# A change to a kernel

A Trainium2 kernel in Tile. Each change is traced through the code before it is run; then its result is given, and at the end why.

## The inputs

From the reference program:

~~~python
D_MODEL = 1024
BATCH = 1
SEQ = 1024
DEPTH = 2
N_MIXERS = 2
N_RWKV_LAYERS = (DEPTH + N_MIXERS - 1) // N_MIXERS
N_DIFF_LAYERS = DEPTH // N_MIXERS
NORM_EPS = 1e-6
RW_HEAD = 64
RW_HEADS = D_MODEL // RW_HEAD
RW_WIDTH = RW_HEADS * RW_HEAD
RW_N_PROJ = 4
RW_N_MIX = 6
DECAY_LORA = max(32, int(round(1.8 * D_MODEL ** 0.5 / 32)) * 32)
ICLR_LORA = max(32, int(round(1.8 * D_MODEL ** 0.5 / 32)) * 32)
GN_EPS = 64e-5
DA_HEADS = 8
DA_QK_DIM = D_MODEL // DA_HEADS // 2
DA_V_DIM = 2 * DA_QK_DIM
DA_WIDTH = DA_HEADS * DA_V_DIM
DA_SUBLN_EPS = 1e-5
ROPE_THETA = 10000.0
Q_BLOCK = 128
PLE_DIM = 256
kernel_name = 'rwkv7_diffattn_interleaved_trunk'
_drawn_inputs = setup_inputs
def setup_inputs(seed: int = 0) -> dict:
    key = jax.random.key(seed)
    ks = iter(jax.random.split(key, 40))
    nrm = lambda shape, s: jax.random.normal(next(ks), shape, jnp.float32) * s
    NA, NB, D, C = N_RWKV_LAYERS, N_DIFF_LAYERS, D_MODEL, RW_WIDTH
    lin = jnp.linspace(0.0, 1.0, C, dtype=jnp.float32)
    return {
        'x': nrm((BATCH, SEQ, D), 1.0),
        'p': nrm((DEPTH, BATCH, SEQ, PLE_DIM), 1.0),
        'rw_norm': 1.0 + nrm((NA, D), 0.05),
        'rw_mu': jax.random.uniform(next(ks), (NA, RW_N_MIX, D), jnp.float32),
        'rw_w_in': nrm((NA, D, RW_N_PROJ * C), D ** -0.5),
        'rw_w0': (-7.0 + 5.0 * lin ** 0.85 + 0.5)[None, :] + nrm((NA, C), 0.1),
        'rw_w1': nrm((NA, D, DECAY_LORA), D ** -0.5),
        'rw_w2': nrm((NA, DECAY_LORA, C), 0.1 * DECAY_LORA ** -0.5),
        'rw_a0': nrm((NA, C), 0.1),
        'rw_a1': nrm((NA, D, ICLR_LORA), D ** -0.5),
        'rw_a2': nrm((NA, ICLR_LORA, C), 0.3 * ICLR_LORA ** -0.5),
        'rw_k_k': 0.85 + nrm((NA, C), 0.05),
        'rw_k_a': 1.0 + nrm((NA, C), 0.05),
        'rw_r_k': nrm((NA, RW_HEADS, RW_HEAD), 0.1),
        'rw_ln_w': 1.0 + nrm((NA, C), 0.05),
        'rw_ln_b': nrm((NA, C), 0.02),
        'rw_w_out': nrm((NA, C, D), C ** -0.5),
        'da_norm': 1.0 + nrm((NB, D), 0.05),
        'da_w_in': nrm((NB, D, 4 * DA_HEADS * DA_QK_DIM + 2 * DA_WIDTH), D ** -0.5),
        'da_lq1': nrm((NB, DA_QK_DIM), 0.1),
        'da_lk1': nrm((NB, DA_QK_DIM), 0.1),
        'da_lq2': nrm((NB, DA_QK_DIM), 0.1),
        'da_lk2': nrm((NB, DA_QK_DIM), 0.1),
        'da_subln': 1.0 + nrm((NB, DA_V_DIM), 0.05),
        'da_w_out': nrm((NB, DA_WIDTH, D), DA_WIDTH ** -0.5),
        'pe_norm': 1.0 + nrm((DEPTH, D), 0.05),
        'pe_w_gate': nrm((DEPTH, D, D), D ** -0.5),
        'pe_w_proj': nrm((DEPTH, PLE_DIM, D), PLE_DIM ** -0.5),
        'final_norm': 1.0 + nrm((D,), 0.05),
    }
def setup_inputs(seed=0):
    import zlib
    import numpy as np
    out = dict(_drawn_inputs(seed))
    spreads = {}
    factors = {'rw_w1': 8.0,
     'rw_w2': 8.0,
     'rw_a0': 3.151,
     'rw_k_k': 3.187,
     'rw_ln_w': 2.747,
     'rw_ln_b': 5.623,
     'da_lq1': 8.0,
     'da_lk1': 8.0,
     'da_lq2': 6.653,
     'da_lk2': 8.0,
     'da_subln': 3.692,
     'pe_norm': 4.604}
    for name, (base, spread) in spreads.items():
        noise = np.random.default_rng([zlib.crc32(name.encode()), seed]).standard_normal(out[name].shape)
        drawn = base * np.exp(spread * noise) if base else spread * noise
        out[name] = __import__('jax').numpy.asarray(drawn.astype(out[name].dtype))
    for name, factor in factors.items():
        out[name] = (out[name] * factor).astype(out[name].dtype)
    return out
~~~

## The kernel

This version passes the check below. Parts that the changes do not touch are left out, as marked.

~~~python
import math
from contextlib import ExitStack
import numpy as np
import concourse.bass as bass
import concourse.tile as tile
from concourse import bass_utils, mybir
from concourse.masks import make_identity
from concourse._compat import with_exitstack
F32 = mybir.dt.float32
F32R = mybir.dt.float32r
BF16 = mybir.dt.bfloat16
I32 = mybir.dt.int32
# ... lines 13 to 15 left out
PSUM = bass.MemoryType.PSUM
DRAM = bass.MemoryType.DRAM
P = 128
D = 1024
SEQ = 1024
KT = D // P
NT = SEQ // P
L = 64
NCH = SEQ // L
LI = 0.8 - 0.6 * math.exp(-0.3)
NEG = -1.0e30
VEC = ["rw_norm", "mu0", "mu1", "mu2", "mu3", "mu4", "mu5", "a0", "k_k", "k_a", "r_k",
# ... lines 28 to 30 left out
def trunk(ctx: ExitStack, tc: tile.TileContext, A, out, stop=None):
    nc = tc.nc
    V, S, G, T = nc.vector, nc.scalar, nc.gpsimd, nc.tensor
    cp = ctx.enter_context(tc.tile_pool(name="const", bufs=1, reuse_waits="tile"))
    dp = ctx.enter_context(tc.tile_pool(name="scratch", bufs=1, space=DRAM))
# ... lines 36 to 39 left out
    vec = {n: vecs[:, i] for i, n in enumerate(VEC)}
    pp_d = [dp.tile([SEQ, D], F32, name=f"pp_d{i}") for i in range(2)]
# ... lines 42 to 44 left out
    sg_d = dp.tile([KT, P, SEQ], F32, name="sg_d")
    def rsqrt(y, a, t):
        V.tensor_scalar(out=y.bitcast(I32), in0=a.bitcast(I32), scalar1=1, scalar2=None,
                        op0=ALU.arith_shift_right)
        V.tensor_scalar(out=y.bitcast(I32), in0=y.bitcast(I32), scalar1=-1.0,
                        scalar2=float(0x5F3759DF), op0=ALU.mult, op1=ALU.add)
        for _ in range(3):
# ... lines 52 to 55 left out
        V.tensor_scalar(out=ms, in0=ss, scalar1=1.0 / n, scalar2=eps, op0=ALU.mult, op1=ALU.add)
    def split(hi, lo, src, lo_eng=None):
        S.activation(hi, src, AF.Copy)
        (lo_eng or G).tensor_tensor(out=lo, in0=src, in1=hi.bitcast(F32), op=ALU.subtract)
    def mm3(ps, ah, al, bh, bl, start, stop):
        T.matmul(ps, lhsT=ah, rhs=bh, start=start, stop=False)
        T.matmul(ps, lhsT=ah, rhs=bl, start=False, stop=False)
        T.matmul(ps, lhsT=al, rhs=bh, start=False, stop=stop)
    alt = [0]
    def copy_alt(o, i):
        alt[0] ^= 1
        if alt[0]:
            S.copy(o, i)
        else:
            V.tensor_copy(out=o, in_=i)
    plast = cp.tile([P, KT, NCH], F32, name="plast")
    ssn = cp.tile([P, NT, 16], F32, name="ssn")
    rn = cp.tile([P, NCH, 2, 4], F32, name="rn")
    bon = cp.tile([P, NT, 16], F32, name="bon")
    HC = NCH // 2
    XB = 16
    NB = lambda nm, **k: tc.tile_pool(name=nm, bufs=1, reuse_waits="tile", **k)
    NP = lambda nm: tc.tile_pool(name=nm, bufs=1, space=PSUM, reuse_waits="tile")
    def ple_load(ly, mk):
        ph, wh = [], []
        for kt in range(2):
            for lst, src, nm in ((ph, A["pT"], "p"), (wh, A["pwp"], "wp")):
                r = mk(f"{nm}{ly}{kt}", F32)
                nc.sync.dma_start(out=r, in_=src[ly, :, kt])
                h, lo = mk(f"{nm}h{ly}{kt}", F32R), mk(f"{nm}l{ly}{kt}", F32R)
# ... lines 86 to 104 stand in the diff
        cA = ab.tile([P, 6, KT], F32, name="cA")
        cB = ab.tile([P, 6, KT], F32, name="cB")
        for g in range(6):
            G.tensor_tensor(out=cB[:, g], in0=vec[f"mu{g}"], in1=vec["rw_norm"], op=ALU.mult)
            G.tensor_tensor(out=cA[:, g], in0=vec["rw_norm"], in1=cB[:, g], op=ALU.subtract)
        ha0 = ab.tile([P, KT], F32, name="ha0")
        G.tensor_scalar(out=ha0, in0=vec["a0"], scalar1=0.5, scalar2=None, op0=ALU.mult)
        hka = ab.tile([P, KT], F32, name="hka")
        G.tensor_scalar(out=hka, in0=vec["k_a"], scalar1=0.5, scalar2=None, op0=ALU.mult)
        hka1 = ab.tile([P, KT], F32, name="hka1")
        G.tensor_scalar(out=hka1, in0=vec["k_a"], scalar1=-0.5, scalar2=1.0, op0=ALU.mult, op1=ALU.add)
        half = lambda hf: slice(hf * 512, hf * 512 + 512)
        def xslot(nm, n=512):
# ... lines 118 to 124 left out
        def make_xm(g, kt, hf):
            h, lo = xslot(f"xm{g}_{kt}_{hf}")
            t = ab.tile([P, 512], F32, tag="xmt", name=f"xmt{g}_{kt}_{hf}", bufs=3)
            hc = hT[:, kt, hf * 512 + 1:hf * 512 + 513]
            if kt % 2:
                V.tensor_scalar(out=t, in0=hc, scalar1=cA[:, g, kt:kt + 1], scalar2=None, op0=ALU.mult)
            else:
                S.activation(t, hc, AF.Copy, scale=cA[:, g, kt:kt + 1])
            V.scalar_tensor_tensor(out=t, in0=hT[:, kt, half(hf)], scalar=cB[:, g, kt:kt + 1], in1=t,
                                   op0=ALU.mult, op1=ALU.add)
            split(h, lo, t, V if kt % 3 == 1 else G)
# ... lines 136 to 138 left out
        def wload(nm, src):
            r = wraw(nm + "r")
            nc.sync.dma_start(out=r, in_=src)
            h, lo = wpair(nm)
            split(h, lo, r)
            return h, lo
        def dense_T(g, src, xm, ev, nxt, tick=lambda: None):
            new = [None, None]
            for jp in range(KT // 2):
                w = [wload(f"w{g}_{2 * jp + q}", src[2 * jp + q].rearrange("p k c -> p (k c)")) for q in range(2)]
                for hf in range(2):
                    for q in range(2):
                        ps = pp.tile([P, 512], F32, tag="mm", name=f"d{g}{2 * jp + q}{hf}", bufs=4)
                        for kt in range(KT):
                            cs = slice(kt * P, (kt + 1) * P)
                            mm3(ps, w[q][0][:, cs], w[q][1][:, cs], *xm[hf][kt], kt == 0, kt == KT - 1)
                        ev(2 * jp + q, hf, ps)
                        tick()
                    if nxt is not None and jp == KT // 2 - 1:
                        new[hf] = make_half(nxt, hf)
            return new
        tri = ab.tile([P, P], F32, name="tri")
        with NB("pl") as pl:
            ss0 = pl.tile([P, NT], F32, name="ss0")
            ms0 = pl.tile([P, NT], F32, name="ms0")
            rs0 = pl.tile([P, NT], F32, name="rs0")
            t0 = pl.tile([P, NT], F32, name="t0")
            def xload(i):
                xt = pl.tile([P, D], F32, tag="x", name=f"x{i}", bufs=4)
                nc.sync.dma_start(out=xt, in_=A["x"][i * P:(i + 1) * P, :])
                return xt
            def xnorm(ts, xs):
                xn = []
                for i, xt in zip(ts, xs):
                    n = pl.tile([P, D], F32, tag="xn", name=f"xn{i}", bufs=3)
                    S.activation(n, xt, AF.Square, accum_out=ss0[:, i:i + 1])
                    xn.append(n)
# ... lines 176 to 178 left out
                for i, xt, n in zip(ts, xs, xn):
                    V.tensor_scalar(out=n, in0=xt, scalar1=rs0[:, i:i + 1], scalar2=None, op0=ALU.mult)
                    for hf in range(2):
                        ps = pp.tile([P, 4, P], F32, tag="tr", name=f"xtr{i}_{hf}", bufs=2)
# ... lines 183 to 185 left out
                        copy_alt(hT[:, hf * 4:hf * 4 + 4, 1 + i * P:1 + (i + 1) * P], ps)
            hs = [[], []]
            def hsplit(hf):
                for kt in range(KT):
# ... lines 190 to 196 stand in the diff
            xnorm((1,), xs[1:2])
            for i in (2, 4, 6):
                for t in (2 * i - 4, 2 * i - 3) if i == 2 else ():
                    ple_proj(pp, 0, t, pw, pst)
# ... lines 201 to 203 left out
                for t in (i, i + 1):
                    ple_proj(pp, 0, t, pw, pst)
            wa = wraw("wa").rearrange("p (k c) -> p k c", c=P)
            nc.sync.dma_start(out=wa, in_=A["wa"])
            nc.sync.dma_start(out=tri, in_=A["tri"])
            lws = []
            for nm, cf in (("c", cA), ("p", cB)):
                t = wraw("lw" + nm).rearrange("p (k c) -> p k c", c=P)
                for g in range(2):
                    gs = slice(g * L, g * L + L)
                    V.tensor_tensor(out=t[:, :, gs], in0=wa[:, :, gs],
                                    in1=cf[:, 4 + g].unsqueeze(2).to_broadcast([P, KT, L]), op=ALU.mult)
                h, lo = wpair("lws" + nm)
                split(h, lo, t.rearrange("p k c -> p (k c)"))
                lws.append((h, lo))
            hsplit(1)
        with NB("cpool") as cpl:
            C = cpl.tile([P, KT, NCH, L + 1], F32, name="C")
# ... lines 222 to 224 left out
            nc.sync.dma_start(out=a2[L:P], in_=A["a2"])
            with NB("lo") as lw:
# ... lines 227 to 230 left out
                def lora(hf):
                    ps = pp.tile([P, 512], F32, tag="aux", name=f"hid{hf}", bufs=2)
                    for kt in range(KT):
                        cs = slice(kt * P, (kt + 1) * P)
                        h, lo = hs[hf][kt]
# ... lines 236 to 249 left out
                        ps = pp.tile([P, 4, 2, L], F32, tag="tr", name=f"cs{i}{hf}", bufs=2)
# ... lines 251 to 265 left out
            with NB("kr") as a3:
                def tmp(nm):
                    return a3.tile([P, HC, L], F32, tag="tmp", name=nm, bufs=6)
                def ev_k(j, hf, ps):
# ... lines 270 to 295 left out
                    sq = tmp(f"kks{j}{hf}")
                    S.activation(sq, kk, AF.Square)
                    pt = pp.tile([P, 8, L], F32, tag="tr", name=f"kst{j}{hf}", bufs=2)
# ... lines 299 to 320 left out
                xm = dense_T(0, A["wT"][0], xm, ev_r, 2)
        tip_cm = tc.tile_pool(name="tip", bufs=1, reuse_waits="tile", side="right")
        tip = tip_cm.__enter__()
        tis = [tip.tile([P, 32, L], F32, name=f"ti{q}") for q in range(4)]
        with NB("iv") as iv:
            def inv4(tag, nm):
                return iv.tile([P, 32, 32], F32, tag=tag, name=nm, bufs=1)
            def inv_steps():
                for q in range(4):
                    nq = iv.tile([P, 4, 2, 4, L], F32, tag="nq", name=f"nq{q}", bufs=1)
                    for cc in range(4):
# ... lines 332 to 334 left out
                        for t, src in ((bb, kb_d), (kk, kkr_d)):
                            for st in range(2):
                                js = slice(4 * st, 4 * st + 4)
                                nc.sync.dma_start(out=t[:, js], in_=src[js, :, c, st].rearrange("j p l -> p j l"))
                        for h in range(2):
# ... lines 340 to 344 left out
                                    T.matmul(pb[o:o + 64, p_], lhsT=bb[hs_, 4 * st + p_], rhs=kk[hs_, 4 * st + p_],
                                             start=True, stop=True)
                            V.tensor_tensor(out=nq[:, cc, h], in0=pb,
# ... lines 348 to 353 stand in the diff
                            r0 = 64 * st + 32 * b
                            V.transpose(nb[r0:r0 + 32],
                                        nqf[r0:r0 + 32, :, 32 * b:32 * b + 32].rearrange("p h t -> p t h"))
                        yield
# ... lines 358 to 364 left out
                    for j in range(31):
                        w, n = j + 1, 31 - j
                        tv = tm[:, 0:n * w].rearrange("p (n w) -> p n w", w=w)
                        V.tensor_tensor(out=tv, in0=tb[:, j:j + 1, 0:w].to_broadcast([P, n, w]),
                                        in1=nb[:, j + 1:32, j:j + 1].to_broadcast([P, n, w]), op=ALU.mult)
                        V.tensor_tensor(out=tb[:, j + 1:32, 0:w], in0=tb[:, j + 1:32, 0:w], in1=tv, op=ALU.add)
                        if j % 4 == 3:
                            yield
                    ea = inv4("ea", f"ea{q}")
                    V.transpose(ea.rearrange("p h s -> p s h"), tb.rearrange("p t s -> p s t"))
                    for st in range(2):
                        for b in (1, 0):
                            r0 = 64 * st + 32 * b
# ... lines 378 to 383 stand in the diff
                        for st in range(2):
                            o = 64 * st
                            pg = pp.tile([P, 16, 32], F32, tag="tr", name=f"pg{q}{hf}{st}", bufs=2)
# ... lines 387 to 389 left out
                            S.copy(gt[o + 32:o + 64, hs_], pg[o + 32:o + 64])
                        yield
                        for st in range(2):
                            o = 64 * st
                            po = pp.tile([P, 16, 32], F32, tag="tr", name=f"po{q}{hf}{st}", bufs=2)
                            for x in range(16):
                                T.matmul(po[o:o + 32, x], lhsT=gt[o + 32:o + 64, hf * 16 + x],
                                         rhs=ti[o + 32:o + 64, hf * 16 + x, 32:64], start=True, stop=True)
                            S.copy(ti[o:o + 32, hs_, 32:64], po[o:o + 32])
                        yield
            bg = inv_steps()
            def tick(n=1):
                for _ in range(n):
                    next(bg, None)
            def ev_g(j, hf, ps):
                e = ab.tile([P, 512], F32, tag="xmt", name=f"ge{j}{hf}", bufs=3)
# ... lines 406 to 412 stand in the diff
                for i in range(NT):
                    x_ = xm[i // 4]
                    ts_ = slice((i % 4) * P, (i % 4 + 1) * P)
                    ps = pp.tile([P, 512], F32, tag="mm", name=f"v{q}{i}", bufs=4)[:, 0:256]
                    for kt in range(KT):
                        cs = slice((kt % 4) * 256, (kt % 4) * 256 + 256)
                        mm3(ps, x_[kt][0][:, ts_], x_[kt][1][:, ts_], wv[kt // 4][0][:, cs], wv[kt // 4][1][:, cs],
                            kt == 0, kt == KT - 1)
                    st = ab.tile([P, 512], F32, tag="xmt", name=f"vst{q}{i}", bufs=3)[:, 0:256]
                    copy_alt(st, ps)
                    nc.sync.dma_start(out=v_d[i * P:(i + 1) * P, q * 256:(q + 1) * 256], in_=st)
# ... lines 424 to 435 stand in the diff
        for st in range(2):
            s_ = co.tile([P, 4, P], F32, name=f"state{st}")
            G.memset(s_, 0.0)
            state.append(s_)
        rks = co.tile([P, KT, 2], F32, name="rks")
        G.memset(rks, 0.0)
        for h in range(2):
            hs = slice(h * 64, h * 64 + 64)
            G.tensor_copy(out=rks[hs, :, h], in_=vec["r_k"][hs])
        lnw = d.tile([P, D], F32, name="lnw")
        nc.sync.dma_start(out=lnw, in_=A["lnw"].to_broadcast([P, D]))
        kview = lambda t: t.rearrange("p (k t) -> p k t", t=P)
        dt_ = lambda tag, nm, bufs=1, dt=F32: d.tile([P, D], dt, tag=tag, name=nm, bufs=bufs)
        units = {}
        def stage1(st, c):
            px = st
            j0 = 4 * st
            u = f"{st}_{c}"
            kkr = co.tile([P, 4, P], F32, tag="kkr", name="kkr" + u, bufs=NU)
            kb = co.tile([P, 4, P], F32, tag="kb", name="kb" + u, bufs=2)
            oc = slice((1 - px) * L, (1 - px) * L + L)
            kbn = co.tile([P, 4, P], F32, tag="kbn", name="kbn" + u, bufs=NU)
            m = co.tile([P, 2, 4, P], F32, tag="m", name="m" + u, bufs=NU)
            units[st, c] = (kkr, kbn, m)
            def load():
# ... lines 461 to 472 left out
            def turn():
                kbp = co.tile([P, 4, P], F32, tag="kbp", name="kbp" + u, bufs=1)
                G.tensor_tensor(out=kbp, in0=kb, in1=plast[:, j0:j0 + 4, c:c + 1].to_broadcast([P, 4, P]),
                                op=ALU.mult)
                pt = pp.tile([P, 4, P], F32, tag="t", name="kbt" + u, bufs=2)
                for p_ in range(4):
                    T.transpose(pt[:, p_], kbp[:, p_], ident)
                S.copy(kbn, pt)
            def mh(h):
                hs = slice(h * 64, h * 64 + 64)
# ... lines 483 to 488 left out
        def chain_x(st, c):
# ... lines 490 to 506 left out
            if c < NCH - 1:
                spl = co.tile([P, 4, L], F32, tag="spl", name="spl" + u, bufs=2)
                for h in range(2):
                    hs = slice(h * 64, h * 64 + 64)
# ... lines 511 to 515 left out
        def chain_u(st, c):
            xs_, ys_, vu, px_, spl, x = ctx_c[st]
            ti = tis[c // 4]
            pu = pp.tile([P, 4, 2, L], F32, tag="us", name=f"u{st}_{c}", bufs=2)
# ... lines 520 to 523 left out
            V.tensor_tensor(out=vu[xs_], in0=pu[xs_],
                            in1=rn[xs_, c].rearrange("p h j -> p j h").unsqueeze(3).to_broadcast([64, 4, 2, L]),
                            op=ALU.mult)
        def chain_s(st, c):
# ... lines 528 to 531 left out
            if c < NCH - 1:
                pS = pp.tile([P, 4, L], F32, tag="us", name=f"s{st}_{c}", bufs=2)
                for h in range(2):
                    hs = slice(h * 64, h * 64 + 64)
                    for p_ in range(4):
                        T.matmul(pS[hs, p_], lhsT=kbn[:, p_, hs], rhs=vu[:, p_, h], start=True, stop=True)
                    V.tensor_tensor(out=state[st][hs, :, hs], in0=pS[hs], in1=spl[hs], op=ALU.add)
            for p_ in range(4):
                for h in range(2):
                    T.matmul(px_[ys_, p_, h], lhsT=m[:, h, p_, rc], rhs=vu[:, p_, h],
                             start=False, stop=True, skip_group_check=True)
            po = (c % 2) * 64
            S.copy(D1[c // 2]["y"][po:po + 64, st * 512:st * 512 + 512], px_[ys_].rearrange("p j h l -> p (j h l)"))
# ... lines 545 to 551 stand in the diff
            split(h, lo, r, V)
            wo.append((h, lo))
        def d1_pieces(i):
            w = D1[i]
            rows = slice(i * P, (i + 1) * P)
            y = w["y"]
            def load():
                w["v"] = dt_("vn", f"vn{i}")
                nc.sync.dma_start(out=w["v"], in_=v_d[rows, :])
                w["sg"] = kview(dt_("sg", f"sg{i}"))
                nc.sync.dma_start(out=w["sg"], in_=sg_d[:, :, rows].rearrange("j p t -> p j t"))
                w["x"] = dt_("xr", f"xr{i}")
                nc.sync.dma_start(out=w["x"], in_=A["x"][rows, :])
            def norm():
# ... lines 566 to 569 left out
                V.tensor_tensor(out=y3, in0=y3, in1=st[:, 0].unsqueeze(2).to_broadcast([P, 16, L]), op=ALU.add)
                sq = dt_("sq", f"ysq{i}")
                S.activation(sq, y, AF.Square)
                w["st"], w["sq"] = st, sq
            def norm2():
                st, sq, vn = w["st"], w["sq"], w["v"]
                y3 = y.rearrange("p (h l) -> p h l", l=L)
                V.tensor_reduce(out=st[:, 1], in_=sq.rearrange("p (h l) -> p h l", l=L), axis=AX.X, op=ALU.add)
                mean_eps(st[:, 1], st[:, 1], L, 64e-5)
                rsqrt(st[:, 2], st[:, 1], st[:, 3])
                V.tensor_tensor(out=y3, in0=y3, in1=st[:, 2].unsqueeze(2).to_broadcast([P, 16, L]), op=ALU.mult)
                G.tensor_tensor(out=y, in0=y, in1=lnw, op=ALU.mult)
                v3 = vn.rearrange("p (h l) -> p h l", l=L)
                G.tensor_tensor(out=v3, in0=v3, in1=bon[:, i].unsqueeze(2).to_broadcast([P, 16, L]), op=ALU.mult)
                V.tensor_tensor(out=y, in0=y, in1=vn, op=ALU.add)
                w["gh"] = kview(dt_("gh", f"gh{i}", 2, F32R))
                w["gl"] = kview(dt_("gl", f"gl{i}", 2, F32R))
                w["ps"] = [None, None]
            def turn(hf):
                yg, gh, gl = w["sg"], w["gh"], w["gl"]
                ps = pp.tile([P, 4, P], F32, tag="t", name=f"ytr{i}{hf}", bufs=2)
                hs = slice(hf * 4, hf * 4 + 4)
                for q in range(4):
                    kt = hf * 4 + q
                    T.transpose(ps[:, q], y[:, kt * P:(kt + 1) * P], ident)
                    V.scalar_tensor_tensor(out=yg[:, kt], in0=ps[:, q], scalar=vec["ln_b"][:, kt:kt + 1],
                                           in1=yg[:, kt], op0=ALU.add, op1=ALU.mult)
                split(gh[:, hs], gl[:, hs], yg[:, hs])
            def mms(hf, k0):
                gh, gl = w["gh"], w["gl"]
                cs = slice(hf * 512, hf * 512 + 512)
                if k0 == 0:
                    w["ps"][hf] = pp.tile([P, 512], F32, tag="mm", name=f"op{i}{hf}", bufs=2)
                for kt in range(k0, k0 + 2):
                    mm3(w["ps"][hf], gh[:, kt], gl[:, kt], wo[kt][0][:, cs], wo[kt][1][:, cs],
                        kt == 0, kt == KT - 1)
                if k0 + 2 == KT:
                    V.tensor_tensor(out=w["x"][:, cs], in0=w["ps"][hf], in1=w["x"][:, cs], op=ALU.add)
                    if hf == 1:
                        nc.sync.dma_start(out=h1_d[rows, :], in_=w["x"])
                        sq = dt_("sq", f"h1sq{i}")
# ... lines 611 to 618 stand in the diff
            while ia < len(a) or ib < len(b):
                if ib >= len(b) or (ia < len(a) and ca / ta <= cb / tb):
                    o.append(a[ia])
                    ca += a[ia][1]
                    ia += 1
                else:
                    o.append(b[ib])
# ... lines 626 to 628 left out
        for f, _ in stage1(0, 0) + stage1(1, 0):
            f()
        later = [[] for _ in range(NCH + 6)]
        ptags = [("y", 3)] * 2 + [("sg", 1), ("vn", 1)] + [("gh", 2)] * 2 + [("gl", 2)] * 2
        rawt = [("xr", 1), ("sq", 1)]
        def pmk(nm, dt):
            tag, n = (ptags if dt is F32R else rawt).pop(0)
            if dt is F32:
                rawt.append((tag, n))
            return dt_(tag, nm, n, dt)
# ... lines 639 to 651 stand in the diff
            if c % 2 == 0:
                D1[c // 2] = {"y": dt_("y", f"y{c // 2}", 3)}
            work = weave(stage1(0, c + 1) + stage1(1, c + 1) if c + 1 < NCH else [], later[c])
# ... lines 655 to 665 left out
            fill(tot * 0.3)
            chain_s(0, c)
            chain_s(1, c)
# ... lines 669 to 703 stand in the diff
        return t
    def stats(pool, nm):
        return pool.tile([P, 1], F32, tag="st1", name=nm, bufs=8)
# ... lines 707 to 711 left out
    def transpose_split(pp, nm, src, hi, lo, scale=None):
        for hf in range(2):
            ps = pp.tile([P, 4, P], F32, tag="tr", name=f"{nm}{hf}", bufs=2)
            for q in range(4):
                T.transpose(ps[:, q], src[:, (hf * 4 + q) * P:(hf * 4 + q + 1) * P], ident)
            h_, l_ = hi(hf), lo(hf)
            if scale is None:
                S.activation(h_, ps, AF.Copy)
                V.tensor_tensor(out=l_, in0=ps, in1=h_.bitcast(F32), op=ALU.subtract)
            else:
                S.activation(h_, ps, AF.Copy, scale=scale)
                V.scalar_tensor_tensor(out=l_, in0=ps, scalar=scale, in1=h_.bitcast(F32),
                                       op0=ALU.mult, op1=ALU.subtract)
    def proj_N(pp, nm, ah, al, w):
        pss = []
        for hf in range(2):
# ... lines 728 to 731 left out
            pss.append(ps)
        return pss
    def ple_tail(mk, pool, nm, pss, h, pp_src):
        th = mk("sq", nm + "th")
        ppt = mk("vn", nm + "pp")
        nc.sync.dma_start(out=ppt, in_=pp_src)
        for hf in range(2):
            cs = slice(hf * 512, hf * 512 + 512)
            S.activation(th[:, cs], pss[hf], AF.Tanh, scale=0.5)
# ... lines 741 to 743 left out
        S.activation(th, h, AF.Square, accum_out=ss)
        return ss
    h2_d = dp.tile([SEQ, D], F32, name="h2_d")
    o_d = dp.tile([SEQ, D], F32, name="o_d")
    def tiles(pool, **bufs):
        def mk(tag, nm, dt=F32):
# ... lines 750 to 758 stand in the diff
            nc.sync.dma_start(out=h1, in_=h1_d[i * P:(i + 1) * P, :])
            rs = rms_rs(d, f"pe{i}", ss1[:, i:i + 1], D, 1e-6)
            n = mk("y", f"n{i}")
            V.tensor_scalar(out=n, in0=h1, scalar1=rs, scalar2=None, op0=ALU.mult)
            gh = kview(mk("gh", f"ph{i}", F32R))
            gl = kview(mk("gl", f"pl{i}", F32R))
            transpose_split(pp, f"ptr{i}", n, lambda hf: gh[:, hf * 4:hf * 4 + 4], lambda hf: gl[:, hf * 4:hf * 4 + 4])
            D2[i] = (h1, gh, gl)
        def mms2(i):
            h1, gh, gl = D2[i]
            D2[i] = (h1, proj_N(pp, f"pg{i}", gh, gl, wg))
        def post2(i):
            h1, pss = D2[i]
            rows = slice(i * P, (i + 1) * P)
            ss = ple_tail(mk, d, f"ple0{i}", pss, h1, pp_d[0][rows, :])
            nc.sync.dma_start(out=h2_d[rows, :], in_=h1)
            rs = rms_rs(d, f"da{i}", ss, D, 1e-6)
            n2 = mk("sg", f"n2{i}")
            V.tensor_scalar(out=n2, in0=h1, scalar1=rs, scalar2=None, op0=ALU.mult)
            D2[i] = n2
        def turn2(i):
            ts_ = slice((i - 1) * P, (i + 1) * P)
            n2s = (D2.pop(i - 1), D2.pop(i))
            for kp in range(KT // 2):
                ps = pp.tile([P, 2, 2, P], F32, tag="tr", name=f"htr{i}{kp}", bufs=2)
                for k2 in range(2):
# ... lines 785 to 788 left out
                    g = vec["da_norm"][:, kt:kt + 1]
                    h_, l_ = hT2[kt][0][:, ts_], hT2[kt][1][:, ts_]
                    S.activation(h_, pf, AF.Copy, scale=g)
# ... lines 792 to 798 stand in the diff
            mms2(i)
            if i % 2 == 0 and i:
                turn2(i - 1)
            post2(i)
        turn2(NT - 1)
# ... lines 804 to 808 left out
    with tc.tile_pool(name="at", bufs=1, reuse_waits="tile") as at, tc.tile_pool(name="psat", bufs=1, space=PSUM, reuse_waits="tile") as pp:
        rc = at.tile([P, NT, 32], F32, name="rc")
        nc.sync.dma_start(out=rc, in_=A["rcos"])
        rsn = at.tile([P, NT, 32], F32, name="rsn")
        nc.sync.dma_start(out=rsn, in_=A["rsin"])
        cmf = at.tile([P, 4, L], F32, tag="rp2", name="cmf", bufs=2).rearrange("p a l -> p (a l)")[:, 0:P]
        nc.sync.dma_start(out=cmf, in_=A["causal"])
        cmb = at.tile([P, P], BF16, name="cmb")
        V.tensor_copy(out=cmb, in_=cmf)
        idb = at.tile([P, P], BF16, name="idb")
        V.tensor_copy(out=idb, in_=ident)
        lamt = at.tile([P, 4, L], F32, tag="rp2", name="lamt", bufs=2)
        nc.sync.dma_start(out=lamt.rearrange("p a l -> p (a l)"), in_=A["lam"].to_broadcast([P, 4 * L]))
# ... lines 822 to 825 left out
        S.activation(lr, lr, AF.Exp)
        nlam = at.tile([P, 1], F32, name="nlam")
        V.tensor_tensor(out=nlam, in0=lr[:, 1:2], in1=lr[:, 0:1], op=ALU.subtract)
        V.tensor_scalar(out=nlam, in0=nlam, scalar1=-LI, scalar2=None, op0=ALU.add)
# ... lines 830 to 833 left out
                r = de.tile([P, D], F32, tag="raw", name=f"dw{h}{k4}r", bufs=RAW)[:, 0:768]
# ... lines 835 to 843 left out
        def pmm(h, i):
            c = H[h]
            w = c["w"]
            ts_ = slice(i * P, (i + 1) * P)
# ... lines 848 to 856 left out
            half = lambda t: t.rearrange("p a (b l) -> p a b l", b=2)
# ... lines 858 to 864 left out
        def qkt(h, i):
            c = H[h]
            pt = pp.tile([P, 2, 2, P], F32, tag="tr", name=f"qkt{h}{i}", bufs=2)
# ... lines 868 to 871 left out
            ts_ = slice(i * P, (i + 2) * P)
# ... lines 873 to 881 left out
        def scores(h, i):
# ... lines 883 to 885 left out
            ts_ = slice(i * P, (i + 1) * P)
# ... lines 887 to 911 left out
        def values(h, i):
# ... lines 913 to 915 left out
            for k0 in range(0, i + 1, 4):
                k1 = min(k0 + 4, i + 1)
                pt = pp.tile([P, 4, P], F32, tag="tr", name=f"at{h}{i}{k0}", bufs=2)
                for kb in range(k0, k1):
                    T.transpose(pt[:, kb - k0], e[:, kb * P:(kb + 1) * P], ident)
                a_ = at.tile([P, 4, P], F32, tag="aT", name=f"aT{h}{i}{k0}", bufs=3)
                copy_alt(a_[:, 0:k1 - k0], pt[:, 0:k1 - k0])
                aT.append(a_)
# ... lines 924 to 927 left out
            S.activation(ob, po, AF.Copy, scale=r[:, 0:1])
            nc.sync.dma_start(out=o_d[i * P:(i + 1) * P, h * P:(h + 1) * P], in_=ob)
        def step(ph, ah, i):
# ... lines 931 to 940 left out
            if i == NT - 1:
# ... lines 942 to 946 left out
        for h in range(DH + 1):
            for i in range(NT):
                step(h, h - 1, i)
    if stop == "L1":
# ... lines 951 to 958 stand in the diff
        for i in range(NT):
            o = og[i]
            nc.sync.dma_start(out=o, in_=o_d[i * P:(i + 1) * P, :])
            sq = mk("sq", f"osq{i}")
            S.activation(sq, o, AF.Square)
            st = d.tile([P, 3, 8], F32, tag="ost", name=f"ost{i}", bufs=2)
            V.tensor_reduce(out=st[:, 0], in_=sq.rearrange("p (h l) -> p h l", l=P), axis=AX.X, op=ALU.add)
# ... lines 966 to 969 left out
            V.tensor_tensor(out=o3, in0=o3, in1=st[:, 1].unsqueeze(2).to_broadcast([P, 8, P]), op=ALU.mult)
        for q in range(4):
            w = []
            for k2 in range(2):
                r = de.tile([P, D], F32, tag="raw", name=f"dg{q}{k2}r", bufs=RAW)
                nc.sync.dma_start(out=r, in_=A["dg"][q, k2].rearrange("p k c -> p (k c)"))
                h, lo = slot(f"dg{q}{k2}")
                split(h, lo, r)
                w.append((h, lo))
            for i in range(NT):
                ts_ = slice(i * P, (i + 1) * P)
                ps = pp.tile([P, 512], F32, tag="mm", name=f"g{q}{i}", bufs=4)[:, 0:256]
                for kt in range(KT):
# ... lines 983 to 994 stand in the diff
            gl = kview(mk("gl", f"ol{i}", F32R))
            transpose_split(pp, f"otr{i}", og[i], lambda hf: gh[:, hf * 4:hf * 4 + 4],
                            lambda hf: gl[:, hf * 4:hf * 4 + 4], scale=sub)
            h2 = mk("vn", f"h2b{i}")
            nc.sync.dma_start(out=h2, in_=h2_d[i * P:(i + 1) * P, :])
            EE[i] = (h2, gh, gl)
        def post(i):
            h2, pss = EE.pop(i)
            for hf in range(2):
                cs = slice(hf * 512, hf * 512 + 512)
                V.tensor_tensor(out=og[i][:, cs], in0=pss[hf], in1=h2[:, cs], op=ALU.add)
            sq = mk("sq", f"h3sq{i}")
# ... lines 1007 to 1013 stand in the diff
            transpose_split(pp, f"ftr{i}", n, lambda hf: gh[:, hf * 4:hf * 4 + 4], lambda hf: gl[:, hf * 4:hf * 4 + 4])
            EE[i] = (gh, gl)
        def postf(i):
            rows = slice(i * P, (i + 1) * P)
            ss = ple_tail(mk, d, f"ple1{i}", EE.pop(i), og[i], pp_d[1][rows, :])
            rs = rms_rs(d, f"fn{i}", ss, D, 1e-6)
            V.scalar_tensor_tensor(out=og[i], in0=og[i], scalar=rs, in1=fin, op0=ALU.mult, op1=ALU.mult)
            nc.sync.dma_start(out=out[rows, :] if not isinstance(out, dict) else out["out"][rows, :], in_=og[i])
        pre(0)
        wg = []
        for i in range(NT):
            if i + 1 < NT:
                pre(i + 1)
# ... lines 1027 to 1033 stand in the diff
                pref(i + 1)
            EE[i] = proj_N(pp, f"fg{i}", *EE[i], wg)
            postf(i)
def _consts():
# ... lines 1038 to 1042 left out
    half = [np.concatenate(p, 1) for p in ((strict, incl), (incl, strict))]
    mm = np.stack([np.concatenate([h, h], 0) for h in half], 1)
# ... lines 1045 to 1049 left out
    tok = lambda a: a.reshape(NT, P, 32).transpose(1, 0, 2)
    return {"tri": tri, "mmask": mm, "causal": causal,
            "rcos": tok(c), "rsin": tok(s)}
def _arrays(inp):
    a = {k: np.asarray(v) for k, v in inp.items()}
    vec = lambda t: t.reshape(KT, P).T
# ... lines 1056 to 1097 left out
~~~

## The check

Each version is built for the chip and then run in the instruction-level simulator with its race detector on. The run must end, and the outputs must be finite and agree with the reference within bounds. A version can fail by a data race, a semaphore race, a deadlock, NaN or inf, wrong values, a read of memory that it has not written, or a refusal by the build. The simulator fills memory that was never written with NaN and refuses most reads of bytes that still belong to an earlier tile. Tile gives a tile its slot at its first write; tiles of one tag take their slots in the order in which the code first writes them, while other ready work may be reordered; a deadlock over slots is found when the kernel is built.

## Change 1, to the kernel above

~~~diff
--- before.py
+++ after.py
@@ -86,19 +86,18 @@
                 split(h, lo, r, V if nm == "p" else G)
                 lst.append((h, lo))
         return ph, wh
-    def ple_half(pp, ly, i, hf, ops, st, mb=4):
+    def ple_half(pp, ly, i, hf, ops, mk, mb=4):
         ph, wh = ops
         ts_, hs = slice(i * P, (i + 1) * P), slice(hf * 512, hf * 512 + 512)
         ps = pp.tile([P, 512], F32, tag="mm", name=f"pps{ly}{i}{hf}", bufs=mb)
         for kt in range(2):
             mm3(ps, ph[kt][0][:, ts_], ph[kt][1][:, ts_], wh[kt][0][:, hs], wh[kt][1][:, hs], kt == 0, kt == 1)
-        copy_alt(st[:, hs], ps)
-        if hf:
-            nc.sync.dma_start(out=pp_d[ly][i * P:(i + 1) * P, :], in_=st)
+        st = mk(f"ppo{ly}{i}{hf}")
+        copy_alt(st, ps)
+        nc.sync.dma_start(out=pp_d[ly][ts_, hs], in_=st)
     def ple_proj(pp, ly, i, ops, mk):
-        st = mk(f"ppo{ly}{i}")
         for hf in range(2):
-            ple_half(pp, ly, i, hf, ops, st)
+            ple_half(pp, ly, i, hf, ops, mk)
     with NB("ab") as ab, NP("psab") as pp:
         hT = ab.tile([P, KT, SEQ + 1], F32, name="hT")
         G.memset(hT[:, :, 0:1], 0.0)
@@ -190,7 +189,7 @@
                     h, lo = xslot(f"hs{kt}{hf}", 513)
                     split(h, lo, hT[:, kt, hf * 512:hf * 512 + 513], V if kt % 2 else G)
                     hs[hf].append((h, lo))
-            pst = lambda nm: pl.tile([P, D], F32, tag="ppo", name=nm, bufs=2)
+            pst = lambda nm: pl.tile([P, 512], F32, tag="ppo", name=nm, bufs=4)
             pw = ple_load(0, lambda nm, dt: wraw(nm) if dt is F32 else pl.tile([P, D], dt, name=nm))
             xs = [xload(i) for i in range(2)]
             xnorm((0,), xs[0:1])
@@ -348,6 +347,7 @@
                                             in1=rn[:, c, h].unsqueeze(2).to_broadcast([P, 4, L]), op=ALU.mult)
                         yield
                     nqf = nq.rearrange("p c h j l -> p (c h j) l")
+                    yield
                     nb = inv4("nb", f"nb{q}")
                     for st in range(2):
                         for b in range(2):
@@ -378,6 +378,7 @@
                             V.transpose(ti[r0:r0 + 32, :, 32 * b:32 * b + 32].rearrange("p h t -> p t h"),
                                         tb[r0:r0 + 32])
                     yield
+                    yield
                     gt = inv4("nb", f"gt{q}")
                     for hf in range(2):
                         hs_ = slice(hf * 16, hf * 16 + 16)
@@ -406,7 +407,7 @@
                 S.activation(e, ps, AF.Tanh, scale=0.5)
                 V.tensor_scalar(out=e, in0=e, scalar1=0.5, scalar2=0.5, op0=ALU.mult, op1=ALU.add)
                 V.tensor_tensor(out=e, in0=ps, in1=e, op=ALU.mult)
-                nc.sync.dma_start(out=sg_d[j, :, half(hf)], in_=e)
+                nc.scalar.dma_start(out=sg_d[j, :, half(hf)], in_=e)
             new = [None, None]
             for q in range(4):
                 wv = [wload(f"wv{q}{k2}", A["wv"][q, k2].rearrange("p k c -> p (k c)")) for k2 in range(2)]
@@ -424,12 +425,35 @@
                     tick(1 + i % 2)
                     if q == 3 and i % 4 == 3:
                         new[i // 4] = make_half(3, i // 4)
-            dense_T(3, A["wT"][2], new, ev_g, None, lambda: tick(2))
+            dense_T(3, A["wT"][2], new, ev_g, None, lambda: tick(3))
             tick(1000)
+    def slot(nm):
+        t = de.tile([P, 2, D], F32R, tag="r", name=nm, bufs=RB)
+        return t[:, 0], t[:, 1]
+    def wrow(nm, src, own=None, scale=None, lo_eng=None):
+        r = de.tile([P, D], F32, tag="raw", name=nm + "r", bufs=RAW)
+        nc.sync.dma_start(out=r, in_=src)
+        if own is None:
+            h, lo = slot(nm)
+        elif isinstance(own, tuple):
+            h, lo = own
+        else:
+            h = own.tile([P, D], F32R, name=nm + "h")
+            lo = own.tile([P, D], F32R, name=nm + "l")
+        if scale is None:
+            split(h, lo, r, lo_eng)
+        else:
+            S.activation(h, r, AF.Copy, scale=scale)
+            V.scalar_tensor_tensor(out=lo, in0=r, scalar=scale, in1=h.bitcast(F32), op0=ALU.mult, op1=ALU.subtract)
+        return h, lo
+    def gate_row(ly, kt, own=None):
+        return wrow(f"pwg{ly}{kt}", A["pwg"][ly, :, kt], own, vec[f"pe{ly}"][:, kt:kt + 1])
     NU = 4
     ss1 = cp.tile([P, NT], F32, name="ss1")
     h1_d = dp.tile([SEQ, D], F32, name="h1_d")
-    with NB("core") as co, NB("d") as d, NP("psco") as pp:
+    with NB("d") as d, NP("psco") as pp:
+        co_cm = NB("core")
+        co = co_cm.__enter__()
         mmask = co.tile([P, 2, P], F32, name="mmask")
         nc.sync.dma_start(out=mmask, in_=A["mmask"])
         state = []
@@ -545,7 +569,7 @@
         D1 = {}
         wo = []
         def wo_row(kt):
-            r = dt_("sq", f"rwo{kt}r")
+            r = dt_("xr" if kt % 2 else "sq", f"rwo{kt}r")
             nc.sync.dma_start(out=r, in_=A["rwo"][:, kt])
             h = d.tile([P, D], F32R, name=f"rwo{kt}h")
             lo = d.tile([P, D], F32R, name=f"rwo{kt}l")
@@ -611,8 +635,9 @@
                         S.activation(sq, w["x"], AF.Square, accum_out=ss1[:, i:i + 1])
             def mk(hf, k0):
                 return lambda: mms(hf, k0)
-            return ([(load, 100), (norm, 1000), (norm2, 1000)], [(lambda: turn(0), 600), (lambda: turn(1), 600)],
-                    *[[(mk(hf, k0), 1280) for k0 in range(0, KT, 2)] for hf in range(2)])
+            m0, m1 = [[(mk(hf, k0), 1280) for k0 in range(0, KT, 2)] for hf in range(2)]
+            return ([(load, 100), (norm, 1000)], [(norm2, 1000)],
+                    [(lambda: turn(0), 600), (lambda: turn(1), 600)] + m0, m1)
         def weave(a, b):
             ta, tb = sum(x[1] for x in a) or 1, sum(x[1] for x in b) or 1
             o, ia, ib, ca, cb = [], 0, 0, 0, 0
@@ -639,13 +664,10 @@
         pw1 = ple_load(1, pmk)
         for kt in range(KT):
             wo_row(kt)
-        pst1 = {}
+        def stp(nm):
+            return co.tile([P, 512], F32, tag="pst", name=nm, bufs=2)
         def ple1(i, hf):
-            def f():
-                if hf == 0:
-                    pst1[i] = dt_("sq" if i % 2 else "xr", f"ppo1{i}")
-                ple_half(pp, 1, i, hf, pw1, pst1[i], 2)
-            return f
+            return lambda: ple_half(pp, 1, i, hf, pw1, stp, 2)
         for i in range(NT):
             later[i // 4] += [(ple1(i, hf), 1280) for hf in range(2)]
         for c in range(NCH):
@@ -669,35 +691,20 @@
             fill(1e9)
             if c % 2:
                 for x, pc in enumerate(d1_pieces(c // 2)):
-                    later[c + 1 + x].extend(pc)
-        for x in later[NCH:]:
-            for f, _ in x:
-                f()
-    tip_cm.__exit__(None, None, None)
+                    later[c + 1 + x - (x > 0 and c == NCH - 1)].extend(pc)
+        co_cm.__exit__(None, None, None)
+        tip_cm.__exit__(None, None, None)
+        RB = 7
+        RAW = 2
+        de = ctx.enter_context(NB("de", side="right"))
+        wg = []
+        tail = [p for x in later[NCH:] for p in x]
+        for n, (f, _) in enumerate(tail):
+            f()
+            if n % 2 and len(wg) < RB:
+                wg.append(gate_row(0, len(wg)))
     if stop == "B":
         return
-    RB = 15
-    RAW = 2
-    de = ctx.enter_context(tc.tile_pool(name="de", bufs=1, reuse_waits="tile"))
-    def slot(nm):
-        t = de.tile([P, 2, D], F32R, tag="r", name=nm, bufs=RB)
-        return t[:, 0], t[:, 1]
-    def wrow(nm, src, own=None, scale=None, lo_eng=None):
-        r = de.tile([P, D], F32, tag="raw", name=nm + "r", bufs=RAW)
-        nc.sync.dma_start(out=r, in_=src)
-        if own is None:
-            h, lo = slot(nm)
-        else:
-            h = own.tile([P, D], F32R, name=nm + "h")
-            lo = own.tile([P, D], F32R, name=nm + "l")
-        if scale is None:
-            split(h, lo, r, lo_eng)
-        else:
-            S.activation(h, r, AF.Copy, scale=scale)
-            V.scalar_tensor_tensor(out=lo, in0=r, scalar=scale, in1=h.bitcast(F32), op0=ALU.mult, op1=ALU.subtract)
-        return h, lo
-    def gate_row(ly, kt, own=None):
-        return wrow(f"pwg{ly}{kt}", A["pwg"][ly, :, kt], own, vec[f"pe{ly}"][:, kt:kt + 1])
     def bcast(pool, nm, src):
         t = pool.tile([P, D], F32, name=nm)
         nc.sync.dma_start(out=t, in_=src.to_broadcast([P, D]))
@@ -750,9 +757,11 @@
             return pool.tile([P, D], dt, tag=tag, name=nm, bufs=bufs[tag])
         return mk
     kview = lambda t: t.rearrange("p (k t) -> p k t", t=P)
-    with tc.tile_pool(name="d", bufs=1, reuse_waits="tile") as d, tc.tile_pool(name="psd", bufs=1, space=PSUM, reuse_waits="tile") as pp:
+    db = ctx.enter_context(NB("db"))
+    hT2 = [[db.tile([P, D], F32R, tag=f"hT{kt}{x}", name=f"hT{kt}{x}", bufs=1) for x in "hl"] for kt in range(KT)]
+    with tc.tile_pool(name="d2", bufs=1, reuse_waits="tile") as d, tc.tile_pool(name="psd", bufs=1, space=PSUM, reuse_waits="tile") as pp:
         mk = tiles(d, y=2, vn=2, sg=3, h=3, sq=1, gh=2, gl=2)
-        wg = [gate_row(0, i, d if i == NT - 1 else None) for i in range(NT)]
+        wg.append(gate_row(0, RB, d))
         D2 = {}
         def pre2(i):
             h1 = mk("h", f"h1b{i}")
@@ -792,7 +801,6 @@
                     V.scalar_tensor_tensor(out=l_, in0=pf, scalar=g, in1=h_.bitcast(F32),
                                            op0=ALU.mult, op1=ALU.subtract)
         pre2(0)
-        hT2 = [slot(f"hT{kt}") for kt in range(KT)]
         for i in range(NT):
             if i + 1 < NT:
                 pre2(i + 1)
@@ -951,8 +959,7 @@
         nc.sync.dma_start(out=out["o"], in_=o_d)
         return
     with tc.tile_pool(name="e", bufs=1, reuse_waits="tile") as d, tc.tile_pool(name="pse", bufs=1, space=PSUM, reuse_waits="tile") as pp:
-        mk = tiles(d, gh=2, gl=2, vn=3, sq=1, n=1)
-        fin = bcast(d, "fin", A["fnorm"])
+        mk = tiles(d, gh=2, gl=2, vn=3, sq=1)
         sub = d.tile([P, 1], F32, name="sub")
         nc.sync.dma_start(out=sub, in_=A["subln"])
         og = [d.tile([P, D], F32, tag="og", name=f"og{i}", bufs=NT) for i in range(NT)]
@@ -983,12 +990,12 @@
                     cs = slice((kt % 4) * 256, (kt % 4) * 256 + 256)
                     mm3(ps, hT2[kt][0][:, ts_], hT2[kt][1][:, ts_], w[kt // 4][0][:, cs], w[kt // 4][1][:, cs],
                         kt == 0, kt == KT - 1)
-                t = d.tile([P, 256], F32, tag="gt", name=f"gt{q}{i}", bufs=3)
+                t = d.tile([P, 256], F32, tag="gt", name=f"gt{q}{i}", bufs=2)
                 S.activation(t, ps, AF.Tanh, scale=0.5)
                 V.scalar_tensor_tensor(out=t, in0=t, scalar=1.0, in1=ps, op0=ALU.add, op1=ALU.mult)
                 os_ = og[i][:, q * 256:(q + 1) * 256]
                 V.tensor_tensor(out=os_, in0=os_, in1=t, op=ALU.mult)
-        wo = [wrow(f"dwo{kt}", A["dwo"][:, kt]) for kt in range(KT)]
+        wo = [wrow(f"dwo{kt}", A["dwo"][:, kt], d if kt == RB else None) for kt in range(KT)]
         EE = {}
         def pre(i):
             gh = kview(mk("gh", f"oh{i}", F32R))
@@ -1007,7 +1014,7 @@
             S.activation(sq, og[i], AF.Square, accum_out=ss1[:, i:i + 1])
         def pref(i):
             rs = rms_rs(d, f"pf{i}", ss1[:, i:i + 1], D, 1e-6)
-            n = mk("n", f"nf{i}")
+            n = mk("vn", f"nf{i}")
             V.tensor_scalar(out=n, in0=og[i], scalar1=rs, scalar2=None, op0=ALU.mult)
             gh = kview(mk("gh", f"fh{i}", F32R))
             gl = kview(mk("gl", f"fl{i}", F32R))
@@ -1027,7 +1034,9 @@
             h2, gh, gl = EE[i]
             EE[i] = (h2, proj_N(pp, f"do{i}", gh, gl, wo))
             post(i)
-            wg.append(gate_row(1, i))
+            wg.append(gate_row(1, i, tuple(db.tile([P, D], F32R, tag=f"hT{i}{x}", name=f"wg1{i}{x}", bufs=1) for x in "hl")))
+        fin = slot("fin")[0].bitcast(F32)
+        nc.sync.dma_start(out=fin, in_=A["fnorm"].to_broadcast([P, D]))
         pref(0)
         for i in range(NT):
             if i + 1 < NT:
~~~

### Trace

1. Hunks in order.
- `ple_half` takes `mk`, makes a `[P, 512]` tile per half, and writes `pp_d[ly][ts_, hs]` by DMA.
- `pst` becomes `[P, 512]` with `bufs=4`.
- Two bare `yield`s enter `inv_steps`.
- `ev_g` stores `sg_d` from `nc.scalar`, and its tick becomes 3.
- `slot`, `wrow` and `gate_row` move up, and `own` may be a tuple.
- Pool `d` opens before `co`, and `co` is closed by hand.
- `wo_row` alternates tags `xr` and `sq`.
- `d1_pieces` is regrouped into four new lists.
- `pst1` becomes `stp` in `co`.
- The tail runs after `co` and `tip` close. `de` opens on the right with `RB = 7`, and seven gate rows load inside the tail.
- `hT2` moves to pool `db`, and layer 1's gate rows reuse its tags.
- `fin` moves to a slot, tag `n` becomes `vn`, `gt` has 2 buffers, and `wo` row 7 lives in `d`.

2. `ple_half`. Do both halves land correctly? For i=3, hf=1, `ts_` is 384:512 and `hs` is 512:1024, and the tile is 512 wide. The old form stored one full row block, and the two stores now cover the same bytes. In layer 0, four 2 KiB slots replace two of 4 KiB, so the size is equal. `st` is written by `copy_alt` and then read by the DMA. `pp_d` is a Tile DRAM tile, so later reads depend on both stores.

3. Yields. Can the generator stop short? It is pulled by `tick(3)` in `dense_T` and then by `tick(1000)`. Eight added yields are far below 1000. Emission position alone changes, while `nb`, `tb` and `gt` keep their internal order. `S.copy` and `V.transpose` operands are untouched.

4. `nc.scalar.dma_start(out=sg_d[...])`. This is a plain fp32 copy with no cast or accumulate, legal on HWDGE from ACT. The Trainium skill's DMA page says queues give no completion order. The later `sg_d` read on `nc.sync` is nevertheless ordered by Tile's tracked dependency on the DRAM tile.

5. `d1_pieces`. For `d1_pieces(i)` appended at c=2i+1, the lists run at: load, norm at 2i+2; norm2 at 2i+3; turns and m0 at 2i+4; m1 at 2i+5. Trips checked by tag:
- `y`, 3 buffers: y(i) is last read at 2i+4. y(i+3) is made at c=2i+6. For the start, layer 1 operands hold two `y` slots until c=1, y0 takes the third, and y1 comes at c=2.
- `sg`, 1 buffer: turn(i) and load(i+1) are both in `later[2i+4]`. The turns were appended at c=2i+1 and the load at c=2i+3, so the turns come first.
- `vn`, 1 buffer: norm2(i) is at 2i+3, before load(i+1).
- `gh`, `gl`, 2 buffers: first written at 2i+4, last read at 2i+5.

6. `xr`, 1 buffer. x(i+1) is loaded at 2i+4, yet x(i) is read by m1 at 2i+5. Is that a cycle? The DMA for x(i+1) must wait for x(i). Its release needs m1(i), `h1sq(i)` and the `h1_d` store. None of these reads x(i+1), so ready work passes it. No cycle closes through this tag alone.

7. `sq`, 1 buffer, is a new inversion. `ysq(i+1)` is written in norm at 2i+4. `later[2i+5]` holds m1(i) first, whose last piece makes `h1sq(i)`, and then norm2(i+1), whose reduce is the last read of `ysq(i+1)`. So `h1sq(i)` waits for a reduce written later. Does that reduce need anything behind `h1sq(i)`? It reads only `sq` and writes `st[:, 1]`. `ysq(i+1)` comes from y(i+1), which is finished at chain c=2i+3. vn(i+1) does not depend on x(i). The reduce is ready independently. Combined with step 6, x(i+1) waits on x(i), on `h1sq(i)`, and on reduce(i+1), and reduce(i+1) does not need x(i+1). The graph is acyclic.

8. Last trips. With c=13: lists at 14, 15, 16, 17. With c=15 the index is 16 for x=0, then 16, 17, 18. `later[16]` is turns and m0 of 6, load, norm, norm2 of 7, which is 9 pieces. `later[17]` is m1(6), turns(7), m0(7), 10 pieces. `later[18]` is 4. The highest index 18 is below 22. Here `ysq(7)` is reduced before `h1sq(6)`. Each operand of piece 7 exists before its reader.

9. Tail gate rows. There are 23 pieces, n odd gives 11 chances, and the loop stops at 7. `wg.append(gate_row(0, RB, d))` supplies row 7. Eight rows in order 0..7 match `KT`.

10. Does a tail piece touch `co` after `co_cm.__exit__`? `load`, `norm2`, `turn` and `mms` show `d`, `pp`, `ident`, `bon`, `lnw`, `wo`, and `dt_` allocates from `d`. The stats tile `st` of `norm` is made in left-out lines, so its pool cannot be read. The printed lines show no `co` use.

11. Pool order. Left side: `d`, then `co`; `co` closes first. Right side: `tip` closes, then `de` opens. `db` opens after `d` closes, under `d2`, `at` and `e`. Both stacks stay LIFO. `slot` uses `de` and `RB` by closure, and both are assigned before the first call. `tip`'s last readers are `chain_u` at c=15, and a `de` write on the bytes they read waits for them.

12. Space. In the core phase the growth is `pst`, 2 × 2 KiB. The total includes left-out chain tiles and cannot be formed. In phase d2: `db` 64 + `de` 56+8 + tags 15 × 4 = 60 + row 8 = 196 KiB; before: 120+8+60+8 = 196. In phase `e`: 32 + 32 (`og`) + 2 + 8 = 74 against 36+4+32+3 = 75, over the same 128.

13. Slots of tag `r`. Earlier 15, of which `hT2` held 8; now 7 rotate. Eight `dg` rows rotate two at a time. `wo` rows 0..6 take all seven and row 7 sits in `d`. `fin = slot("fin")` comes after the loop whose last `proj_N` frees `wo`, and no one waits on it earlier. Its fp32 view is written by DMA and read in `postf`.

14. `db` tag reuse. `wg1{i}{x}` takes `hT{i}{x}` with `bufs=1`. The last reads of `hT2` are the `mm3` calls of the `dg` loop, before `proj_N(..., wo)`. Types and sizes match, `[P, D]` F32R. The tuple branch `h, lo = own` feeds the scale branch, which writes both halves before `wg` is read.

15. Tag `vn` in `e`, 3 buffers: `nf(i+1)`, then ple `pp(i)`. `nf` is freed by its transposes, and `h2b` is gone by `post(7)`. No mutual wait.

16. Weighing. No fault follows from the printed lines. The riskiest new access is `h1sq(i)` on the single `sq` slot ahead of the reduce of `ysq(i+1)`, closed by `V.tensor_reduce(out=st[:, 1], in_=sq...)` depending on nothing later. Remaining doubts are the pool of `st` in `norm` and the 4 KiB in `co`. The forecast is that the version should pass.

Verdict before the run: it passes the check (chance of passing: 77 in 100).

### Result

The version passed the check.

## Why change 1 passed

A near version deadlocked:

~~~text
DeadlockException: Deadlock detected!
Tile h2b3_17293 (needed by I-17294, InstDMACopy from kernel.py::1005) is waiting for a slot of tag 'vn' of pool 'e' (bufs=3); all of that tag's slots are held by h2b0_17121, h2b1_17139, h2b2_17216.
Tile pwg11r_17272 (needed by I-17273, InstDMACopy from kernel.py::435) is waiting for a slot of tag 'raw' of pool 'de' (bufs=2); all of that tag's slots are held by dwo7r_17100, pwg10r_17195.
Tile dwo7_17102 (needed by I-17103, InstActivation from kernel.py::58) is waiting for a slot of tag 'r' of pool 'de' (bufs=7); all of that tag's slots are held by dwo0_17067, dwo1_17072, dwo2_17077, dwo3_17082, dwo4_17087, dwo5_17092, dwo6_17097.
[cut]
~~~

From that version to this one (the hunks that bear on the fault; 2 others are left out):

~~~diff
--- before.py
+++ after.py
@@ -436,4 +436,6 @@
         if own is None:
             h, lo = slot(nm)
+        elif isinstance(own, tuple):
+            h, lo = own
         else:
             h = own.tile([P, D], F32R, name=nm + "h")
@@ -757,5 +759,5 @@
     kview = lambda t: t.rearrange("p (k t) -> p k t", t=P)
     db = ctx.enter_context(NB("db"))
-    hT2 = [[db.tile([P, D], F32R, name=f"hT{kt}{x}") for x in "hl"] for kt in range(KT)]
+    hT2 = [[db.tile([P, D], F32R, tag=f"hT{kt}{x}", name=f"hT{kt}{x}", bufs=1) for x in "hl"] for kt in range(KT)]
     with tc.tile_pool(name="d2", bufs=1, reuse_waits="tile") as d, tc.tile_pool(name="psd", bufs=1, space=PSUM, reuse_waits="tile") as pp:
         mk = tiles(d, y=2, vn=2, sg=3, h=3, sq=1, gh=2, gl=2)
@@ -990,10 +991,10 @@
                     mm3(ps, hT2[kt][0][:, ts_], hT2[kt][1][:, ts_], w[kt // 4][0][:, cs], w[kt // 4][1][:, cs],
                         kt == 0, kt == KT - 1)
-                t = d.tile([P, 256], F32, tag="gt", name=f"gt{q}{i}", bufs=3)
+                t = d.tile([P, 256], F32, tag="gt", name=f"gt{q}{i}", bufs=2)
                 S.activation(t, ps, AF.Tanh, scale=0.5)
                 V.scalar_tensor_tensor(out=t, in0=t, scalar=1.0, in1=ps, op0=ALU.add, op1=ALU.mult)
                 os_ = og[i][:, q * 256:(q + 1) * 256]
                 V.tensor_tensor(out=os_, in0=os_, in1=t, op=ALU.mult)
-        wo = [wrow(f"dwo{kt}", A["dwo"][:, kt]) for kt in range(KT)]
+        wo = [wrow(f"dwo{kt}", A["dwo"][:, kt], d if kt == RB else None) for kt in range(KT)]
         EE = {}
         def pre(i):
@@ -1034,5 +1035,7 @@
             EE[i] = (h2, proj_N(pp, f"do{i}", gh, gl, wo))
             post(i)
-            wg.append(gate_row(1, i))
+            wg.append(gate_row(1, i, tuple(db.tile([P, D], F32R, tag=f"hT{i}{x}", name=f"wg1{i}{x}", bufs=1) for x in "hl")))
+        fin = slot("fin")[0].bitcast(F32)
+        nc.sync.dma_start(out=fin, in_=A["fnorm"].to_broadcast([P, D]))
         pref(0)
         for i in range(NT):
~~~

The tightest place is tag `r` of pool `de`, cut to `RB = 7` while the output projection keeps all `KT` = 8 `dwo` rows live. `proj_N(pp, f"do{i}", gh, gl, wo)` is called with the whole list for each i, so no row is released until the last call. An eighth row from `slot` would wait on `dwo0`, whose release needs projections that need the eighth row. The line `wrow(f"dwo{kt}", A["dwo"][:, kt], d if kt == RB else None)` sends row 7 to its own tile in `d`.

The near version's message shows that wait: `dwo7` wants a slot held by `dwo0` to `dwo6`. Its raw tile `dwo7r` then stays held, `pwg10r` fills the other `raw` slot and `pwg11r` waits. `h2b0` to `h2b2` hold `vn`, since `post` likely never gets its projection.

The layer 1 gate rows now use `db` tags `hT{i}{x}`, free after the `dg` loop, through the `tuple` branch, so they no longer wait on `dwo` slots. Moving `fin`, dropping tag `n` and cutting `gt` frees 9 KiB in pool `e` for the 8 KiB row. In the earlier kernel, `RB = 15` gave the eight `dwo` rows room once the `dg` loop had finished with `hT2`.

On a chip. No chip run of this version is shown, and a pass in the simulator leaves that open.

The trace in hindsight. The forecast was right. Step 13 decided it: seven slots, `wo` rows 0..6 in them, row 7 in `d`; step 14 closed the gate rows. Recounted and agreeing: 9, 10 and 4 tail pieces, 23 in all, 11 odd trips, highest index 18; 196 KiB in `d2`; 74 against 75 KiB in `e`. Step 16 ranked the `sq` slot as riskiest, while the near version broke on the row slots; the `sq` order also passed. Step 10 rested on left-out lines for the pool of `st` in `norm`, and step 12 could not total the core phase. The pass settles both for the build and the simulator.

To carry over. When a change cuts a rotating tag's buffer count, count the tiles that one later loop reads on every trip; if they exceed the slots, check that each extra tile has its own home and that tiles loaded inside that loop do not draw on the same tag.
